# A change to a kernel

A Trainium2 kernel in raw Bass for eight cores. Each change is traced through the code before it is run; then its result is given, and at the end why.

## The inputs

From the reference program:

~~~python
D_MODEL = 2048
BATCH = 2
SEQ = 4096
DEPTH = 2
DEC_BATCH = 16
DEC_SEQ = 32
PAST_LEN = 1024
CHUNK = 64
N_MIXERS = 2
N_CONV_LAYERS = (DEPTH + N_MIXERS - 1) // N_MIXERS
N_ATTN_LAYERS = DEPTH // N_MIXERS
CONV_K = 31
N_HEADS = 32
N_KV_HEADS = 4
HEAD_DIM = 64
GROUP = N_HEADS // N_KV_HEADS
WINDOW = 128
N_BUCKETS = 32
MAX_DISTANCE = 128
D_FF = 5632
FFN_K = 3
EPS = 1e-6
NEG_INF = -1e30
ATTN_SCALE = HEAD_DIM ** -0.5
def setup_inputs(seed: int = 0) -> dict:
    key = jax.random.key(seed)
    ks = iter(jax.random.split(key, 40))
    D = D_MODEL
    win_cache = min(WINDOW, PAST_LEN)
    def nrm(shape, scale):
        return jax.random.normal(next(ks), shape, jnp.float32) * scale
    return {
        "x_prompt": nrm((BATCH, SEQ, D), 1.0),
        "x_sample": nrm((DEC_BATCH, DEC_SEQ, D), 1.0),
        "c_prompt": nrm((BATCH, D), 1.0),
        "c_sample": nrm((DEC_BATCH, D), 1.0),
        "cache_conv": nrm((N_CONV_LAYERS, DEC_BATCH, CONV_K - 1, D), 0.5),
        "cache_k": nrm((N_ATTN_LAYERS, DEC_BATCH, win_cache, N_KV_HEADS, HEAD_DIM), 1.0),
        "cache_v": nrm((N_ATTN_LAYERS, DEC_BATCH, win_cache, N_KV_HEADS, HEAD_DIM), 1.0),
        "cache_ffn": nrm((DEPTH, DEC_BATCH, FFN_K - 1, D_FF), 1.0),
        "w_mod": nrm((DEPTH, D, 6 * D), 0.5 * D ** -0.5),
        "b_mod": nrm((DEPTH, 6 * D), 0.02),
        "g_norm": 1.0 + nrm((DEPTH, 4, D), 0.05),
        "conv_w_in": nrm((N_CONV_LAYERS, D, 2 * D), D ** -0.5),
        "conv_b_in": nrm((N_CONV_LAYERS, 2 * D), 0.02),
        "conv_w_dw": nrm((N_CONV_LAYERS, CONV_K, D), CONV_K ** -0.5),
        "conv_b_dw": nrm((N_CONV_LAYERS, D), 0.02),
        "conv_ln_g": 1.0 + nrm((N_CONV_LAYERS, D), 0.05),
        "conv_ln_b": nrm((N_CONV_LAYERS, D), 0.02),
        "conv_w_out": nrm((N_CONV_LAYERS, D, D), D ** -0.5),
        "conv_b_out": nrm((N_CONV_LAYERS, D), 0.02),
        "attn_w_q": nrm((N_ATTN_LAYERS, D, N_HEADS * HEAD_DIM), D ** -0.5),
        "attn_w_k": nrm((N_ATTN_LAYERS, D, N_KV_HEADS * HEAD_DIM), D ** -0.5),
        "attn_w_v": nrm((N_ATTN_LAYERS, D, N_KV_HEADS * HEAD_DIM), D ** -0.5),
        "attn_w_o": nrm((N_ATTN_LAYERS, N_HEADS * HEAD_DIM, D), (N_HEADS * HEAD_DIM) ** -0.5),
        "attn_sinks": nrm((N_ATTN_LAYERS, N_HEADS), 0.5),
        "rel_bias": nrm((N_BUCKETS, N_HEADS), 0.3),
        "ffn_w_up": nrm((DEPTH, D, 2 * D_FF), D ** -0.5),
        "ffn_w_dw": nrm((DEPTH, FFN_K, D_FF), FFN_K ** -0.5),
        "ffn_b_dw": nrm((DEPTH, D_FF), 0.02),
        "ffn_w_down": nrm((DEPTH, D_FF, D), D_FF ** -0.5),
    }
~~~

## The kernel

This version passes the check below. Parts that the changes do not touch are left out, as marked.

~~~python
from contextlib import ExitStack
import numpy as np
import concourse.bass as bass
import concourse.mybir as mybir
from concourse.bass_utils import run_bass_kernel_spmd
F32 = mybir.dt.float32
BF16 = mybir.dt.bfloat16
AF = mybir.ActivationFunctionType
ALU = mybir.AluOpType
D = 2048
NCH = 16
DFF = 5632
# ... lines 13 to 25 left out
MODG = {"start": [(0, b, b + 1) for p in range(8) for b in (8 + p, p)], "conv": [(0, 16, 40)], "ffn0": [(0, 40, 48), (1, 0, 40)], "ffn1": [(1, 40, 48)]}
# ... lines 27 to 39 left out
    def up(self, step, by=1):
        self.n += by
        self.at[step] = self.n
        return self.sem, by
# ... lines 44 to 47 left out
def _pv_layout():
    off = {}
    n = 0
    for name, cols in [("gnorm", 8 * 16), ("bmod", 2 * 96), ("cbin", 32), ("cwdw", 512), ("eye", 32), ("cbdw", 16),
# ... lines 52 to 56 left out
PVO, NV = _pv_layout()
# ... lines 58 to 113 left out
class Prog:
# ... lines 115 to 120 left out
    def dram(self):
        nc = self.nc
        I = lambda n, s: nc.dram_tensor(n, s, F32, kind="ExternalInput").ap()
# ... lines 124 to 126 left out
        self.cconv = I("cconv", [128, NCH, 2, 30])
        self.ck = I("ck", [128, 2, 2, 128])
        self.cv = I("cv", [128, 2, 256])
# ... lines 130 to 150 left out
    def alloc(self, ctx):
# ... lines 152 to 157 left out
        self.PV = sb("PV", [128, NV], F32)
# ... lines 159 to 162 left out
        self.SQ = [sb(f"SQ{i}", [128, 480], BF16) for i in range(NSQ)]
# ... lines 164 to 177 left out
        if ph == "in":
            a, b = W0[t]
            o, n = RO[0][t], b - a
        else:
            a, b = STEP[ph][2][t]
            o, n = RO[STEP[ph][0]][t], b - a
        x = self.R[:, o:o + 16 * n].rearrange("p (c t) -> p c t", c=NCH)
        o += 16 * n
        row = [self.R[:, o + k * n:o + (k + 1) * n] for k in range(5 if ph == "in" else 8)]
        if ph == "in":
            return x, [], row[0:4], None, row[4]
        return x, row[0:4], row[4:6] + row[0:2], row[6], row[7]
    def z(self, t):
        a, b = RT[0][t]
        o, n = RO[0][t] + 16 * (b - a), b - a
        return self.Rb[:, 2 * o:2 * o + NCH * n].rearrange("p (c t) -> p c t", c=NCH)
    def conv_mem(self):
        R, Rb = self.R, self.Rb
        o = RO[0][0]
        self.XC, self.WD, self.UB, self.SIG = [], [], [], []
        for i in range(2):
            self.XC.append(Rb[:, 2 * o:2 * o + 4 * XW].rearrange("p (i t) -> p i t", i=4)); o += 2 * XW
        for i in range(2):
            self.WD.append(Rb[:, 2 * o:2 * o + 1024].rearrange("p (g m) -> p g m", m=32)); o += 512
        assert o <= RO[0][0] + 16 * 448
        o = RO[0][1]
        for i in range(2):
# ... lines 205 to 210 stand in the diff
        o = RO[0][2]
        w = T - 30
        self.S1, self.S2, self.MU = [R[:, o + k * w:o + (k + 1) * w] for k in range(3)]; o += 3 * w
        self.A = [R[:, o + k * 450:o + (k + 1) * 450] for k in range(3)]; o += 3 * 450
        self.ONESF = R[:, o:o + 128]; o += 128
        assert o <= RO[0][2] + 16 * 448
    def attn_mem(self):
        R, Rb = self.R, self.Rb
        o = 0
        def f32(n):
            nonlocal o
            v = R[:, o:o + n]
            o += n
            return v
        def b16(n):
            nonlocal o
            v = Rb[:, 2 * o:2 * o + n]
            o += (n + 1) // 2
            return v
        def queries(n):
            return b16(8 * n * 128).rearrange("p (c n q) -> p c n q", c=8, n=n)
        self.Q = [queries(5), queries(6), None]
        self.KSTATE = f32(2 * 128).rearrange("p (k t) -> p k t", k=2)
        self.KSNEW = f32(2 * 2 * 32).rearrange("p (k s t) -> p k s t", k=2, s=2)
        o = 16 * (RT[1][0][1] - RT[1][0][0])
        self.KT = b16(2 * 1280).rearrange("p (k t) -> p k t", k=2)
        self.V = b16(10 * 256).rearrange("p (j f) -> p j f", j=10)
# ... lines 238 to 253 left out
        self.S = [f32(4 * 194).rearrange("p (j c k) -> p j c k", j=2, c=2) for _ in range(4)]
# ... lines 255 to 278 left out
    def signals(self, ctx):
        for n in ("mm",
                  "sq",
                  "ev",
                  "root",
                  "hn",
                  "sg",
                  "zz",
                  "gel",
                  "ex",
                  "rstd",
                  "tn",
                  "res",
                  "modv",
                  "dg",
                  "u",
                  "ln",
                  "gc",
                  "hid",
                  "bt",
                  "kv",
                  "sb",
                  "mx",
                  "den",
                  "pt",
                  "pn",
                  "oo",
                  "d_be", "d_bw", "d_bt", "d_bs",
# ... lines 307 to 313 stand in the diff
                               None if self.counted is None else self.counted[n])
    def note(self, key):
        return self.notes[key] if self.known is None and key in self.notes else (self.known or {}).get(key, 0)
    def weight_plan(self):
        L = []
        def mods(stage, step=0, steps=1):
            for layer, b in _share(_mod_blocks(stage), step, steps):
                L.append((("mod", layer, b), self.w_mod[layer, b]))
        for p in range(8):
            mods("start", p, 8)
            if p == 0:
                L.append((("in", 0), self.w_in[0]))
# ... lines 326 to 332 stand in the diff
            if layer == 1:
                L.append((("k", 0), self.w_k[0]))
                L.append((("v", 0), self.w_v[0]))
                for b in range(8):
                    L.append((("q", b), self.w_q[b]))
                for b in range(8):
                    L.append((("o", b), self.w_o[b]))
            for j in range(NJ):
                L.append((("up", layer, j), self.w_up[layer, j]))
                if j >= HEAD:
                    mods(("ffn0", "ffn1")[layer], j - HEAD, NJ - HEAD)
            for i in range(NCH):
                for hh in range(2):
                    L.append((("down", layer, i, hh), self.w_down[layer, i, hh]))
        self.plan, self.plan_ix = [], {}
        seen, spans, was = {"u": 0, "d": 0}, [], None
        for k, (name, src) in enumerate(L):
            kind, size, n = ("d", 2816, 7) if name[0] == "down" else ("u", 4096, 5)
            if k == 17:
                seen[kind] = 0
            if was is not None and was != kind:
                seen[kind] = min(range(n), key=lambda s: max(
                    kk for kk in range(k) if spans[kk][0] < (s + 1) * size and spans[kk][1] > s * size))
            if name == ("in", 0):
                i = 4
            elif k < 17:
                i = seen[kind] % 4
# ... lines 360 to 369 left out
    def pvc(self, name, col):
        o = PVO[name] + col
        return self.PV[:, o:o + 1]
    def pe(self, h):
        S, PS = self.sigs, self.PS
        mm, ev = S["mm"], S["ev"]
# ... lines 376 to 401 left out
        def add_squares(ph, kind, t, c, w):
            if c == 0:
                take(("st", ph, kind, t), (S["root"], (kind, ph, t)), STB[t])
            h.wait_ge(*S["sq"]((ph, kind, t, c)))
            q = self.note(("sq", ph, kind, t, c))
            acc(("st", ph, kind, t, c), PS[STB[t]][:, 0:w], [(self.ONES[:, :], self.SQ[q][:, 0:w])], c == 0, c == NCH - 1)
# ... lines 408 to 412 left out
        def mods(stage, step=0, steps=1):
            for layer, b in _share(_mod_blocks(stage), step, steps):
                k, wt = weights(("mod", layer, b))
                at = _mod_blocks(stage).index((layer, b))
                bi = MODB
                if stage == "start":
                    p = at // 2
                    bi = (4, 7)[p % 2]
                    if at % 2 == 0:
                        take(("mod", stage, p), (S["modv"], ("start", p)), bi)
                elif at == 0:
                    take(("mod", stage), (S["modv"], ("evac", stage)), MODB)
                for jj in range(2):
                    o = 3 * (2 * at + jj)
                    acc(("mod", layer, 2 * b + jj), PS[bi][:, o:o + 3],
                        [(wt[:, c, jj * 128:(jj + 1) * 128], self.SCB[:, c, :]) for c in range(NCH)])
                self.notes["last", k] = ("mod", layer, 2 * b + 1)
        def conv(c):
            X, WD = self.XC[c % 2], self.WD[c % 2]
            h.wait_ge(*S["dg"](c))
            h.wait_ge(*S[f"xc{c % 2}"]((c, 15)))
            for n, (a, b) in enumerate(CVT):
                bi = take(("cv", c, n), (ev, ("cv", c, n)))
                for g in range(8):
                    for i in range(4):
                        x = h.matmul(PS[bi][32 * i:32 * i + 32, 0:b - a], lhsT=WD[:, i * 8 + g, :],
                                     rhs=X[:, i, a + 4 * g:b + 4 * g], start=(g == 0), stop=(g == 7))
                x.then_inc(*mm.up(("cv", c, n)))
# ... lines 441 to 510 left out
        def up(layer, j, t):
            a, b = FT[layer][t]
            ph = ("out", "o")[layer]
            k, wt = weights(("up", layer, j))
            np2 = b - a + 2
            bg = take(("g", layer, j, t), (ev, ("g", layer, j, t)))
            acc(("g", layer, j, t), PS[bg][:, 0:np2], [(wt[:, c, 0:128], self.hh(layer, t)[:, c, :]) for c in range(NCH)])
            if j < HEAD and t == 1:
                x_squares(ph, 2, {2: 12, 3: 16}[j])
            bv = take(("v", layer, j, t), (S["hid"], (layer, j, t)))
            acc(("v", layer, j, t), PS[bv][:, 0:b - a],
                [(wt[:, c, 128:256], self.hh(layer, t, a, b)[:, c, :]) for c in range(NCH)])
            if t == 2:
                self.notes["last", k] = ("v", layer, j, t)
        def ffn(layer):
# ... lines 526 to 531 left out
            for j in range(HEAD, NJ):
                for t in range(3):
                    up(layer, j, t)
                mods(("ffn0", "ffn1")[layer], j - HEAD, NJ - HEAD)
# ... lines 536 to 624 left out
        def scores(u):
# ... lines 626 to 629 left out
            if jobs == (17,):
                h.wait_ge(*S["pl"]("ks"))
# ... lines 632 to 664 left out
        def weighted(u):
# ... lines 666 to 668 left out
            if u == 0:
                h.wait_ge(*S["pl"]("vz"))
# ... lines 671 to 707 left out
        h.wait_ge(*S["pl"]("ones"))
# ... lines 709 to 717 left out
                    if p == 0:
                        freed = (S["sg"], (0, t)) if what == "g" else (S["u"], ("u", 0, t) if t < 2 else ("us", 0))
                        take(key, freed)
                    bi = self.notes["bank", key]
                    for kk in (2 * p, 2 * p + 1):
                        x = h.matmul(PS[bi][:, 0:b - a], lhsT=wt[:, kk, o:o + 128], rhs=self.h0(t)[:, kk, :],
                                     start=(kk == 0), stop=(kk == NCH - 1))
                    if p == 7:
                        x.then_inc(*mm.up(key))
            self.notes["last", k] = key
        for t in range(3):
            x_squares("in", t, NCH)
        h.wait_ge(*S["zz"]("scb"))
        use([0, 1, 2, 3, 5, 6])
        for p in range(8):
            mods("start", p, 8)
            if p > 0:
                first_rows(p - 1)
        first_rows(7)
        use([0, 1, 2, 3, 5, 6, 7])
        mods("conv", 0, NCH)
        for c in range(1, NCH):
            k, wt = weights(("in", c))
            for t, (a, b) in enumerate(W0):
                bg = take(("g", c, t), (S["sg"], (c, t)))
                acc(("g", c, t), PS[bg][:, 0:b - a], [(wt[:, kk, 128:256], self.h0(t)[:, kk, :]) for kk in range(NCH)])
# ... lines 744 to 751 stand in the diff
            lo, hi = a - 30, b - 30
            bi = take(("lsum", t), (S["ln"], ("mu", t)))
            h.wait_ge(*S["pl"](("acc", NCH - 2, t)))
            h.wait_ge(*ev(("cv", NCH - 1, t)))
            sq = self.SQ[self.note(("sq", "ln", NCH - 1, t))][:, 0:b - a]
            acc(("lsum", t), PS[bi][:, 0:b - a], [(self.ONESF, self.S1[:, lo:hi]), (self.ONES[:, :], self.z(t)[:, NCH - 1, :])])
            bi = take(("lsq", t), (S["ln"], ("var", t)))
            acc(("lsq", t), PS[bi][:, 0:b - a], [(self.ONESF, self.S2[:, lo:hi]), (self.ONES[:, :], sq)])
        use(range(5))
        proj("out", lambda t, c: self.z(t)[:, c, :], lambda t: S["zz"]((t, NCH - 1)))
        ffn(0)
        attn_proj()
        attention()
        ffn(1)
    def queries(self, b, ii, t, n):
        return self.Q[t][:, (2 * b + ii) % 8, n - (0, 5, 11)[t], :]
    def heads_out(self, b, lo, hi):
        if b < 4:
            return self.O0[:, 2 * b:2 * b + 2, lo - 222:hi - 222]
        t = [n for n in range(3) if RT[1][n][0] <= lo < RT[1][n][1]][0]
        return self.hh(1, t, lo, hi)[:, 2 * b:2 * b + 2, :]
    def act(self, h):
        S, PS = self.sigs, self.PS
        mm, ev, sq = S["mm"], S["ev"], S["sq"]
        ring = {"q": 0, "old": [None] * NSQ}
        done = {}
        def bank(key):
            return PS[self.note(("bank", key))]
        def next_sq(key, taken):
# ... lines 781 to 786 left out
            return self.SQ[q]
        def x_squares(ph, t, n):
            x = self.tile(ph, t)[0]
            w = x.shape[2]
            for c in range(done.get(("x", ph, t), 0), n):
                buf = next_sq((ph, "x", t, c), ("mm", ("st", ph, "x", t, c)))
# ... lines 793 to 798 left out
        def root(ph, kind, t):
            out = self.tile(ph, t)[3 if kind == "p" else 4]
            h.wait_ge(*mm(("st", ph, kind, t, NCH - 1)))
            h.activation(out=out, in_=PS[STB[t]][:, 0:out.shape[1]], func=AF.Sqrt, scale=1.0 / D, bias=EPS
                         ).then_inc(*S["root"].up((kind, ph, t)))
        def norm(ph, t, n):
# ... lines 805 to 811 left out
            TN = self.tile(ph, t)[2]
# ... lines 813 to 828 left out
        def output(ph, i, t, bias):
# ... lines 830 to 839 left out
            buf = next_sq((ph, "p", t, i), ("mm", ("st", ph, "p", t, i)))
# ... lines 841 to 866 left out
        def gate_out(layer, j, t):
            g, gs, _, npc = self.gate(layer, t)
            h.wait_ge(*mm(("g", layer, j, t)))
            if j:
                h.wait_ge(*S["gc"]((layer, j - 1, t)))
                if t == 2:
                    h.wait_ge(*S["pl"](("fst", layer, j - 1)))
# ... lines 874 to 878 left out
        def gelu(layer, j, t):
            cv = self.gate(layer, t)[2]
            h.wait_ge(*S["gc"]((layer, j, t)))
            h.activation(out=cv, in_=cv, func=AF.Gelu_apprx_tanh).then_inc(*S["gel"].up((layer, j, t)))
        def ffn(layer):
# ... lines 884 to 909 left out
            h.wait_ge(*S["pl"](("fst", layer, NJ - 1)))
# ... lines 911 to 926 left out
        def conv_out(c):
            bias = self.pvc("cbdw", c)
            for t, (a, b) in enumerate(CVT):
                z = self.z(t)[:, c, :]
                src = bank(("cv", c, t))
                npc = min(b, TP) - a
                h.wait_ge(*mm(("cv", c, t)))
                if (c, t) == (12, 0):
                    h.wait_ge(*S["d_bw"]("bd"))
                h.activation(out=z[:, 0:npc], in_=src[:, 0:npc], func=AF.Identity, bias=bias)
                buf = next_sq(("ln", c, t), ("pl", ("acc", c, t)) if c < NCH - 1 else ("mm", ("lsq", t)))
                if t == 2:
                    new = src[:, npc:npc + 124].rearrange("p (s t) -> p s t", s=2)[:, :, 30:62]
                    h.activation(out=z[:, npc:npc + 64].rearrange("p (s t) -> p s t", s=2), in_=new, func=AF.Identity, bias=bias)
                    h.activation(out=buf[:, npc:npc + 64].rearrange("p (s t) -> p s t", s=2), in_=new, func=AF.Square, bias=bias)
                h.activation(out=buf[:, 0:npc], in_=src[:, 0:npc], func=AF.Square, bias=bias).then_inc(*ev.up(("cv", c, t)))
        def query(i, t):
# ... lines 944 to 947 left out
            h.wait_ge(*S["pl"](("q0", t)))
            h.activation(out=out[0:64, :, 0:64], in_=src[0:64], func=AF.Copy, scale=0.125)
            h.activation(out=out[64:128, :, 64:128], in_=src[64:128], func=AF.Copy, scale=0.125).then_inc(*ev.up(("q", i, t)))
        def softmax(u):
            _, _, _, jobs = ATTN[u]
            rows, nm, den = self.S[u % 4], self.NM[u % 4], self.DEN[u % 4]
            h.wait_ge(*S["mx"](u))
            for j, n in enumerate(jobs):
                lo = 32 if n == 17 else 0
                for ii in range(2):
                    g = 2 * j + ii
                    x = h.activation(out=rows[:, j, ii, lo:193], in_=rows[:, j, ii, lo:193], func=AF.Exp,
                                     bias=nm[:, g:g + 1], accum_out=den[:, g:g + 1])
            x.then_inc(*S["ex"].up(u))
        h.wait_ge(*S["d_pv"]("pv"))
        cT = self.PV[:, PVO["cT"]:PVO["cT"] + 48].rearrange("p (s c) -> p c s", s=3)
        h.activation(out=self.SCB[:, :, :], in_=cT, func=AF.Silu).then_inc(*S["zz"].up("scb"))
        for t in range(3):
            x_squares("in", t, NCH)
            root("in", "x", t)
        for p in range(8):
            for t in range(3):
                norm("in", t, 2 * p + 2)
        n = 0
        for c in range(NCH):
            for t, (a, b) in enumerate(W0):
                h.wait_ge(*mm(("g", c, t)))
                if n >= 2:
                    pc, pt = divmod(n - 2, 3)
                    h.wait_ge(*S["u"](("u", pc, pt) if pt < 2 else ("us", pc)))
# ... lines 978 to 984 stand in the diff
            h.wait_ge(*mm(("lsum", t)))
            h.activation(out=self.MU[:, a - 30:b - 30], in_=bank(("lsum", t))[:, 0:b - a], func=AF.Copy, scale=1.0 / D
                         ).then_inc(*S["ln"].up(("mu", t)))
        for t, (a, b) in enumerate(RT[0]):
            h.wait_ge(*S["ln"](("var", t)))
            h.activation(out=self.S2[:, a - 30:b - 30], in_=self.S1[:, a - 30:b - 30], func=AF.Sqrt, bias=EPS
                         ).then_inc(*S["root"].up(("ln", t)))
        silu(0, NCH)
        h.wait_ge(*S["d_out"]("ust"))
        proj("out", "cbout")
        ffn(0)
        h.wait_ge(*S["d_rs"](("down0", 0)))
        for t, (a, b) in enumerate(FT[0]):
            if t == 0:
                x_squares("down0", 1, NCH)
                root("down0", "x", 1)
            for kk in range(2):
                h.wait_ge(*mm(("k", kk, t)))
                h.activation(out=self.KT[:, kk, a - KEY0:b - KEY0], in_=bank(("k", kk, t))[:, 0:b - a], func=AF.Copy
                             ).then_inc(*ev.up(("k", kk, t)))
                if t == 1:
                    x_squares("down0", 2, [4, 7][kk])
            for v, j in enumerate(VJ[t]):
                h.wait_ge(*mm(("vt", j)))
                m = 128 if j < 9 else 64
                h.activation(out=self.V[0:m, j, :], in_=bank(("vt", j))[0:m, 0:256], func=AF.Copy).then_inc(*ev.up(("vt", j)))
# ... lines 1011 to 1014 left out
            if t == 2:
                h.wait_ge(*S["d_rs"](("down0", 1)))
# ... lines 1017 to 1028 left out
        h.wait_ge(*S["d_rs"](("down0", 2)))
        for u in range(len(ATTN)):
# ... lines 1031 to 1033 left out
            for n in _between(OFILL, u):
                if n == 0:
                    h.wait_ge(*S["d_out"](("vss1", 1)))
# ... lines 1037 to 1039 left out
    def dve(self, h):
        S, PS = self.sigs, self.PS
        mm, ev = S["mm"], S["ev"]
# ... lines 1043 to 1045 left out
        def rstd(ph, kind, t):
            st = self.tile(ph, t)[3 if kind == "p" else 4]
            h.wait_ge(*S["root"]((kind, ph, t)))
            h.reciprocal(out=st, in_=st).then_inc(*S["rstd"].up((kind, ph, t)))
        def norm(ph, t, n):
            x, _, TN, _, st = self.tile(ph, t)
            for c in range(done.get(("n", ph, t), 0), n):
# ... lines 1053 to 1056 left out
                h.tensor_tensor(out=TN[c % 4], in0=x[:, c, :], in1=st, op=ALU.mult).then_inc(*S["tn"].up((ph, t, c)))
            done["n", ph, t] = max(n, done.get(("n", ph, t), 0))
        def resid(ph, t, n):
            layer, kg, tiles, _ = STEP[ph]
            a, b = tiles[t]
            x, XS, _, st, _ = self.tile(ph, t)
# ... lines 1063 to 1068 left out
            for c in range(first, n + 1):
                if c < n:
                    for (lo, hi, s) in _seq_pieces(a, b):
                        y = h.scalar_tensor_tensor(out=x[:, c, lo - a:hi - a], in0=src[:, c, lo - a:hi - a],
                                                   scalar=self.DER[:, layer, kg, c, s:s + 1], in1=st[:, lo - a:hi - a],
                                                   op0=ALU.mult, op1=ALU.mult)
# ... lines 1075 to 1082 left out
        def derive(layer, which, gidx, kder, is_gate):
            g = self.PV[:, PVO["gnorm"] + (layer * 4 + gidx) * 16: PVO["gnorm"] + (layer * 4 + gidx + 1) * 16]
            gb = g.unsqueeze(2).broadcast_to([128, NCH, 3])
            src = self.MODT[:, layer, which * 16:(which + 1) * 16, :]
            dst = self.DER[:, layer, kder, :, :]
            if is_gate:
                x = h.tensor_tensor(out=dst, in0=src, in1=gb, op=ALU.mult)
            else:
                x = h.scalar_tensor_tensor(out=dst, in0=src, scalar=1.0, in1=gb, op0=ALU.add, op1=ALU.mult)
            x.then_inc(*S["modv"].up(("der", layer, kder)))
        def evac_mod(stage):
            at = 0
            h.wait_ge(*mm(("mod", MODG[stage][-1][0], 2 * MODG[stage][-1][2] - 1)))
            for layer, b0, b1 in MODG[stage]:
                lo, n = 2 * b0, 2 * (b1 - b0)
                o = PVO["bmod"] + layer * 96 + lo
                x = h.tensor_tensor(out=self.MODT[:, layer, lo:lo + n, :],
                                    in0=PS[MODB][:, at * 3:(at + n) * 3].rearrange("p (j s) -> p j s", s=3),
                                    in1=self.PV[:, o:o + n].unsqueeze(2).broadcast_to([128, n, 3]), op=ALU.add)
# ... lines 1102 to 1104 left out
        def gate_conv(layer, j, t):
            g, gs, cv, npc = self.gate(layer, t)
            gc = S["gc"]
            wo = PVO["fwdw"] + layer * 3 * NJ
            wk = [self.PV[:, wo + k * NJ + j: wo + k * NJ + j + 1] for k in range(3)]
            bo = self.PV[:, PVO["fbdw"] + layer * NJ + j: PVO["fbdw"] + layer * NJ + j + 1]
            h.wait_ge(*ev(("g", layer, j, t)))
            if t == 0:
                o = 222 - FT[layer][0][0] + 2
                h.tensor_scalar(out=g[:, o:o + 2], in0=g[:, o:o + 2], scalar1=self.pvc("hm", 0), scalar2=None, op0=ALU.mult
                                ).then_inc(*gc.up((layer, j, "hm")))
                h.wait_ge(*gc((layer, j, "hm")))
            parts = [([g[:, k:k + npc] for k in range(3)], cv[:, 0:npc])]
            if t == 2:
                h.wait_ge(*S["pl"](("pre", layer, j)))
                parts.append(([gs[:, :, k:k + 32] for k in range(3)], cv[:, npc:npc + 64].rearrange("p (s t) -> p s t", s=2)))
            if j:
                h.wait_ge(*S["hid"]((layer, j - 1, t)))
            for src, dst in parts:
                x = h.tensor_scalar(out=dst, in0=src[0], scalar1=wk[0], scalar2=bo, op0=ALU.mult, op1=ALU.add)
            x.then_inc(*gc.up((layer, j, t, 0)))
            h.wait_ge(*gc((layer, j, t, 0)))
            for src, dst in parts:
                x = h.scalar_tensor_tensor(out=dst, in0=src[1], scalar=wk[1], in1=dst, op0=ALU.mult, op1=ALU.add)
            x.then_inc(*gc.up((layer, j, t, 1)))
            h.wait_ge(*gc((layer, j, t, 1)))
            for src, dst in parts:
                x = h.scalar_tensor_tensor(out=dst, in0=src[2], scalar=wk[2], in1=dst, op0=ALU.mult, op1=ALU.add)
            x.then_inc(*gc.up((layer, j, t)))
        def hidden(layer, j, t):
            _, _, cv, _ = self.gate(layer, t)
            w = FT[layer][t][1] - FT[layer][t][0]
            if j == 0:
                h.wait_ge(*S["d_rs"]((("out", "o")[layer], t)))
            h.wait_ge(*S["gel"]((layer, j, t)))
            h.wait_ge(*mm(("v", layer, j, t)))
            h.tensor_tensor(out=self.hid(layer, t, j), in0=cv, in1=bank(("v", layer, j, t))[:, 0:w], op=ALU.mult
# ... lines 1142 to 1176 left out
            evac_mod(("ffn0", "ffn1")[layer])
            if layer == 0:
                derive(0, 5, 3, 3, True)
                derive(1, 1, 0, 0, False)
                derive(1, 2, 1, 1, True)
                derive(1, 4, 2, 2, False)
            else:
                derive(1, 5, 3, 3, True)
        h.wait_ge(*mm("be"))
        h.tensor_copy(out=self.BE[0:32, 0:255], in_=bank("be")[0:32, 0:255]).then_inc(*S["bt"].up("be"))
        h.wait_ge(*S["d_pv"]("pv"))
        for t in range(3):
            rstd("in", "x", t)
        ob = PVO["bmod"]
        for p in range(8):
            h.wait_ge(*mm(("mod", 0, 2 * p + 1)))
            for n, lo in ((2 * p, 16 + 2 * p), (2 * p + 1, 2 * p)):
                x = h.tensor_tensor(out=self.MODT[:, 0, lo:lo + 2, :],
                                    in0=PS[(4, 7)[p % 2]][:, 6 * n:6 * n + 6].rearrange("p (j s) -> p j s", s=3),
                                    in1=self.PV[:, ob + lo:ob + lo + 2].unsqueeze(2).broadcast_to([128, 2, 3]), op=ALU.add)
            x.then_inc(*S["modv"].up(("start", p)))
            h.wait_ge(*S["modv"](("start", p)))
            g = self.PV[:, PVO["gnorm"] + 2 * p:PVO["gnorm"] + 2 * p + 2].unsqueeze(2).broadcast_to([128, 2, 3])
            h.scalar_tensor_tensor(out=self.DER[:, 0, 0, 2 * p:2 * p + 2, :], in0=self.MODT[:, 0, 16 + 2 * p:18 + 2 * p, :], scalar=1.0,
                                   in1=g, op0=ALU.add, op1=ALU.mult).then_inc(*S["modv"].up(("first", p)))
            for t in range(3):
                norm("in", t, 2 * p + 2)
# ... lines 1204 to 1214 stand in the diff
            for t, (a, b) in enumerate(W0):
                src = bank(("a", c, t))
                sig = self.SIG[(c * 3 + t) % 2]
                pb = min(b, TP)
                h.wait_ge(*mm(("a", c, t)))
                h.wait_ge(*S["sg"]((c, t)))
                h.scalar_tensor_tensor(out=U[:, 30 + a:30 + pb], in0=src[:, 0:pb - a], scalar=self.pvc("cbin", c), in1=sig[:, 0:pb - a],
                                       op0=ALU.add, op1=ALU.mult).then_inc(*u.up(("u", c, t)))
                if b > TP:
                    ps3 = src[:, TP - a:T - a].rearrange("p (s t) -> p s t", s=2)
                    sg3 = sig[:, TP - a:T - a].rearrange("p (s t) -> p s t", s=2)
                    h.scalar_tensor_tensor(out=samp[:, :, 30:62], in0=ps3, scalar=self.pvc("cbin", c), in1=sg3, op0=ALU.add, op1=ALU.mult)
                    h.scalar_tensor_tensor(out=self.USTATE[:, c, 0:30], in0=src[:, 1218 - a:TP - a], scalar=self.pvc("cbin", c),
                                           in1=sig[:, 1218 - a:TP - a], op0=ALU.add, op1=ALU.mult)
                    h.scalar_tensor_tensor(out=self.USTATE[:, c, 30:90].rearrange("p (s t) -> p s t", s=2), in0=ps3[:, :, 2:32],
                                           scalar=self.pvc("cbin", c), in1=sg3[:, :, 2:32], op0=ALU.add, op1=ALU.mult
                                           ).then_inc(*u.up(("us", c)))
# ... lines 1232 to 1237 stand in the diff
        ln = S["ln"]
        for t, (a, b) in enumerate(RT[0]):
            mu, var = self.MU[:, a - 30:b - 30], self.S1[:, a - 30:b - 30]
            h.wait_ge(*ln(("mu", t)))
            h.tensor_tensor(out=var, in0=mu, in1=mu, op=ALU.mult).then_inc(*ln.up(("mu2", t)))
            h.wait_ge(*mm(("lsq", t)))
            h.wait_ge(*ln(("mu2", t)))
            h.scalar_tensor_tensor(out=var, in0=bank(("lsq", t))[:, 0:b - a], scalar=1.0 / D, in1=var,
                                   op0=ALU.mult, op1=ALU.subtract).then_inc(*ln.up(("var", t)))
        for t, (a, b) in enumerate(RT[0]):
            w = b - a
            mu, z, rstd_t = self.MU[:, a - 30:b - 30], self.z(t), self.S2[:, a - 30:b - 30]
            h.wait_ge(*S["root"](("ln", t)))
            h.reciprocal(out=rstd_t, in_=rstd_t).then_inc(*ln.up(("r", t)))
            h.wait_ge(*ln(("r", t)))
            for c in range(NCH + 1):
                if c < NCH:
                    n = NCH * t + c
                    if n >= 3:
                        h.wait_ge(*S["zz"](divmod(n - 3, NCH)))
                    h.tensor_tensor(out=self.A[n % 3][:, 0:w], in0=z[:, c, :], in1=mu, op=ALU.subtract).then_inc(*ln.up(("d", t, c)))
                if c > 0:
                    A = self.A[(NCH * t + c - 1) % 3][:, 0:w]
                    h.wait_ge(*ln(("d", t, c - 1)))
                    h.tensor_tensor(out=A, in0=A, in1=rstd_t, op=ALU.mult).then_inc(*ln.up(("y", t, c - 1)))
        ffn(0)
# ... lines 1264 to 1267 left out
        h.tensor_scalar(out=self.KM[0:1, :], in0=self.PV[0:1, PVO["hm"]:PVO["hm"] + 1], scalar1=-1.0, scalar2=30000.0,
                        op0=ALU.add, op1=ALU.mult).then_inc(*bt.up("km"))
        h.wait_ge(*S["hn"](("down0", 1, NCH - 1)))
        h.wait_ge(*S["d_rs"](("down0", 1)))
# ... lines 1272 to 1278 left out
        for i in range(4):
            h.tensor_copy(out=self.ID[32 * i:32 * i + 32, 32 * i:32 * i + 32],
                          in_=self.PV[32 * i:32 * i + 32, PVO["eye"]:PVO["eye"] + 32])
        h.tensor_scalar(out=self.MR[0:1, :, :], in0=self.MR[0:1, :, :], scalar1=self.KM[0:1, 0:1], scalar2=None, op0=ALU.mult
# ... lines 1283 to 1293 left out
        h.wait_ge(*S["d_rs"](("down0", 2)))
# ... lines 1295 to 1323 left out
        def maximum(u):
            m, lo = len(ATTN[u][3]), 32 if ATTN[u][3] == (17,) else 0
            h.wait_ge(*S["sb"]((u, m - 1)))
            h.wait_ge(*S["pl"](("sink", u)))
# ... lines 1328 to 1354 left out
    def pool(self, h):
        S, mm, pl = self.sigs, self.sigs["mm"], self.sigs["pl"]
# ... lines 1357 to 1367 left out
        def mods(stage, step=0, steps=1):
            for layer, b in _share(_mod_blocks(stage), step, steps):
                loads_to(("mod", layer, b))
        def ffn(layer):
            g, gs, _, npc = self.gate(layer, 2)
            for j in range(NJ):
                loads_to(("up", layer, j))
                if j == 0:
                    h.wait_ge(*S["hn"]((("out", "o")[layer], 2, NCH - 1)))
                    h.wait_ge(*S["d_cf"]("cf"))
                else:
                    h.wait_ge(*S["gc"]((layer, j - 1, 2)))
                h.tensor_copy(out=gs[:, :, 0:2], in_=self.CFFN[:, layer, j, :, :]).then_inc(*pl.up(("pre", layer, j)))
                h.wait_ge(*S["ev"](("g", layer, j, 2)))
                if layer == 1 and j == 0:
                    h.wait_ge(*S["d_out"]("fst0"))
                h.tensor_copy(out=self.FST[:, j, 0:2], in_=g[:, npc:npc + 2])
                h.wait_ge(*pl(("pre", layer, j)))
                h.tensor_copy(out=self.FST[:, j, 2:6].rearrange("p (s t) -> p s t", s=2), in_=gs[:, :, 32:34]
                              ).then_inc(*pl.up(("fst", layer, j)))
                if j >= HEAD:
                    mods(("ffn0", "ffn1")[layer], j - HEAD, NJ - HEAD)
            for i in range(NCH):
                for hh in range(2):
                    loads_to(("down", layer, i, hh), 6)
        def sums(c):
            for t, (a, b) in enumerate(RT[0]):
                s1, s2 = self.S1[:, a - 30:b - 30], self.S2[:, a - 30:b - 30]
                h.wait_ge(*S["ev"](("cv", c, t)))
                sq = self.SQ[self.note(("sq", "ln", c, t))][:, 0:b - a]
                if c == 0:
                    h.tensor_copy(out=s1, in_=self.z(t)[:, c, :])
                    h.tensor_copy(out=s2, in_=sq).then_inc(*pl.up(("acc", c, t)))
                else:
                    h.wait_ge(*pl(("acc", c - 1, t)))
                    h.tensor_tensor(out=s1, in0=s1, in1=self.z(t)[:, c, :], op=ALU.add)
                    h.tensor_tensor(out=s2, in0=s2, in1=sq, op=ALU.add).then_inc(*pl.up(("acc", c, t)))
        h.memset(self.ONES[:, :], 1.0).then_inc(*pl.up("ones"))
        h.wait_ge(*S["d_x1"](3))
        mods("start")
        loads_to(("in", 0))
        h.wait_ge(*S["tn"](("in", 2, NCH - 1)))
        h.memset(self.ONESF, 1.0)
# ... lines 1411 to 1425 stand in the diff
        loads_to(("out", 0))
        sums(14)
        for b in range(8):
            loads_to(("out", b))
        ffn(0)
        loads_to(("k", 0))
        for t in range(2):
            h.wait_ge(*S["d_rs"](("down0", t)))
            h.wait_ge(*S["hn"](("down0", t, NCH - 1)))
            if t == 0:
                for q in range(2):
                    h.memset(self.Q[q], 0.0).then_inc(*pl.up(("q0", q)))
        h.memset(self.Q[2], 0.0).then_inc(*pl.up(("q0", 2)))
        h.memset(self.VE, 0.0)
        h.memset(self.VO, 0.0).then_inc(*pl.up("v0"))
        loads_to(("v", 0))
        loads_to(("q", 0))
        h.wait_ge(*S["ev"](("vt", 9)))
        h.wait_ge(*pl("v0"))
        h.tensor_copy(out=self.VE[0:64, :, :], in_=self.V[0:64, :, :]).then_inc(*pl.up("ve"))
        h.wait_ge(*pl("ve"))
        h.tensor_copy(out=self.VO[64:128, :, :], in_=self.V[64:128, 0:9, :]).then_inc(*pl.up("vz"))
        h.wait_ge(*S["d_ak"]("ak"))
        h.wait_ge(*S["d_rs"](("down0", 2)))
        h.wait_ge(*S["hn"](("down0", 2, NCH - 1)))
        h.wait_ge(*pl("vz"))
        h.tensor_copy(out=self.KS[:, :, :, 0:128], in_=self.CK[:, :, :, :])
        h.tensor_copy(out=self.VSC[:, :, :], in_=self.CVI[:, :, :])
        h.tensor_copy(out=self.KS[:, :, :, 128:160], in_=self.KT[:, :, TP - KEY0:T - KEY0].rearrange("p k (s t) -> p k s t", s=2)
                      ).then_inc(*pl.up("ks"))
        def sink(u):
            b = ATTN[u][2]
            return h.tensor_copy(out=self.S[u % 4][:, :, :, 192],
                                 in_=self.PV[:, PVO["sink"] + 2 * b:PVO["sink"] + 2 * b + 2].unsqueeze(1).broadcast_to([128, 2, 2]))
        for u in range(4):
            sink(u).then_inc(*pl.up(("sink", u)))
        for u in range(len(ATTN)):
# ... lines 1463 to 1467 left out
            h.tensor_tensor(out=self.P[u % 3][:, 0:m, :, lo:192], in0=self.S[u % 4][:, 0:m, :, lo:192],
                            in1=self.DEN[u % 4][:, 0:2 * m].rearrange("p (j c) -> p j c", c=2).unsqueeze(3).broadcast_to([128, m, 2, 192 - lo]),
                            op=ALU.mult).then_inc(*S["pn"].up(u))
            if u + 4 < len(ATTN):
                sink(u + 4).then_inc(*pl.up(("sink", u + 4)))
# ... lines 1473 to 1478 left out
    def sp(self, h):
        S, mm = self.sigs, self.sigs["mm"]
        out = S["d_out"]
        def old_rows(ph, t):
# ... lines 1483 to 1485 left out
            XS = self.tile(ph, t)[1]
# ... lines 1487 to 1495 left out
        def step(ph):
            for t, (a, b) in enumerate(STEP[ph][2]):
                if ph == "down0" and t == 2:
                    h.wait_ge(*S["hn"]((ph, 0, NCH - 1)))
                    h.wait_ge(*S["d_rs"]((ph, 0)))
                    key_bias(0)
                old_rows(ph, t)
                h.wait_ge(*S["res"]((ph, t, NCH - 1)))
                h.dma_start(out=self.rs[ph][:, NCH * a:NCH * b].rearrange("p (c t) -> p c t", c=NCH), in_=self.tile(ph, t)[0]
                            ).then_inc(*S["d_rs"].up((ph, t), 16))
        def key_bias(kk):
            h.wait_ge(*S["d_bw"]("bd"))
            for f in range(2):
                src = bass.AP(self.bd.tensor, (16 * f + 8 * kk) * 64 * 256 + 63, [[255, 64], [64 * 256, 8], [1, 192]])
                h.dma_start(out=self.BT[64 * f:64 * f + 64, :, :], in_=src).then_inc(*S["d_bt"].up((kk, f), 16))
        def sample_bias(kk):
            for f in range(2):
                for s in range(2):
                    src = bass.AP(self.bd.tensor, (16 * f + 8 * kk) * 64 * 256 + 63, [[255, 32], [64 * 256, 8], [1, 160]])
                    o = 64 * f + 32 * s
                    h.dma_start(out=self.BS[o:o + 32, :, :], in_=src).then_inc(*S["d_bs"].up((kk, 2 * f + s), 16))
        h.dma_start(out=self.PV[:, :], in_=self.pvec).then_inc(*S["d_pv"].up("pv", 16))
        h.dma_start(out=self.EB[0:32, :], in_=self.ebase).then_inc(*S["d_be"].up("eb", 16))
        h.dma_start(out=self.RB[0:32, :], in_=self.relb).then_inc(*S["d_be"].up("rb", 16))
        for t, (a, b) in enumerate(W0):
            x, w = self.tile("in", t)[0], b - a
            for q in range(4):
                h.dma_start(out=x[:, 4 * q:4 * q + 4, :],
# ... lines 1524 to 1529 stand in the diff
            h.wait_ge(*S["u"](("hm", c)))
            h.wait_ge(*S["pl"](("samp", c)))
            if c >= 2:
                h.wait_ge(*mm(("cv", c - 2, 2)))
            U, X = self.UB[c % 2], self.XC[c % 2]
            for i in range(4):
                for j in range(4):
                    h.dma_start(out=X[32 * j:32 * j + 32, i, :], in_=U[32 * i:32 * i + 32, j:j + XW]
                                ).then_inc(*S[f"xc{c % 2}"].up((c, 4 * i + j), 16))
            if c == 2:
                h.wait_ge(*S["bt"]("be"))
                h.dma_start(out=self.bd[:, :, 0:255], in_=self.BE[0:32, 0:255].unsqueeze(1).broadcast_to([32, 64, 255])
                            ).then_inc(*S["d_bw"].up("bd", 16))
        h.wait_ge(*S["u"](("us", NCH - 1)))
        h.dma_start(out=self.o_ust, in_=self.USTATE[:, :, :]).then_inc(*out.up("ust", 16))
        step("out")
        h.wait_ge(*S["pl"](("fst", 0, NJ - 1)))
        h.dma_start(out=self.o_fst[:, 0, :, :], in_=self.FST[:, :, :]).then_inc(*out.up("fst0", 16))
        step("down0")
        h.wait_ge(*S["hn"](("down0", 1, NCH - 1)))
        h.wait_ge(*S["d_rs"](("down0", 1)))
        sample_bias(0)
        h.wait_ge(*S["hn"](("down0", 2, NCH - 1)))
        h.wait_ge(*S["d_rs"](("down0", 2)))
        h.dma_start(out=self.CK[:, :, :, :], in_=self.ck).then_inc(*S["d_ak"].up("ck", 16))
        h.dma_start(out=self.CVI[:, :, :], in_=self.cv).then_inc(*S["d_ak"].up("ak", 16))
        h.wait_ge(*S["d_ak"]("ak"))
# ... lines 1557 to 1575 left out
        h.wait_ge(*S["pl"](("fst", 1, NJ - 1)))
# ... lines 1577 to 1656 left out
def _prep_core(inp, core):
# ... lines 1658 to 1661 left out
    X = np.zeros((T, D), np.float32)
# ... lines 1663 to 1670 left out
    def put(name, arr):
        arr = np.asarray(arr, np.float32).reshape(128, -1)
        pv[:, PVO[name]:PVO[name] + arr.shape[1]] = arr
# ... lines 1674 to 1678 left out
    put("cwdw", w.reshape(8, 4, NCH, 4, 32).transpose(1, 4, 2, 3, 0))
    put("eye", np.tile(np.eye(32, dtype=np.float32), (4, 1)))
# ... lines 1681 to 1688 left out
    pv[:, PVO["hm"]] = 1.0 if seg > 0 else 0.0
# ... lines 1690 to 1696 left out
    cc = f("cache_conv")[0, 2 * core:2 * core + 2]
    m["cconv"] = np.ascontiguousarray(cc.reshape(2, 30, NCH, 128).transpose(3, 2, 0, 1))
    ck = f("cache_k")[0, 2 * core:2 * core + 2]
    m["ck"] = np.ascontiguousarray(ck.reshape(2, 128, 2, 128).transpose(3, 2, 0, 1))
    cv = f("cache_v")[0, 2 * core:2 * core + 2]
    m["cv"] = np.ascontiguousarray(cv.reshape(2, 128, 256).transpose(1, 0, 2))
# ... lines 1703 to 1754 left out
~~~

## The check

Each version is built for the chip and then run in the instruction-level simulator with its race detector on. The run must end, and the outputs must be finite and agree with the reference within bounds. A version can fail by a data race, a semaphore race, a deadlock, NaN or inf, wrong values, a read of memory that it has not written, or a refusal by the build. The simulator fills memory that was never written with NaN and refuses most reads of bytes that still belong to an earlier tile. The race detector takes semaphore waits and drains, with what follows from them, as order. Queue order serves between TensorE's matmuls and transposes, except in the row-tile case below; on another engine it does not order a compute instruction's write after an earlier compute instruction's read, whatever the distance. It also counts as data races, when nothing orders them, two engines on one PSUM bank and 32-partition quadrant, reads included; two matmuls from different row tiles of one tiling mode into one bank and quadrant; and two Pool instructions in which different Q7 cores both read or both write the same 16 partitions, the cores being counted from each operand's start partition. A wait on an engine's compute instruction covers its earlier compute instructions. Most reads of SBUF or PSUM bytes last written under another tensor's name are refused, padding included.

## Change 1, to the kernel above

~~~diff
--- before.py
+++ after.py
@@ -205,6 +205,7 @@
             self.UB.append(Rb[:, 2 * o:2 * o + UW]); o += UW // 2
         for i in range(2):
             self.SIG.append(R[:, o:o + 512]); o += 512
+        self.CC01 = self.SQ[1][:, 0:240].bitcast(F32).rearrange("p (c s t) -> p c s t", c=2, s=2)
         self.USTATE = R[:, o:o + NCH * 90].rearrange("p (c t) -> p c t", c=NCH); o += NCH * 90
         self.CCONV = R[:, o:o + NCH * 60].rearrange("p (c s t) -> p c s t", c=NCH, s=2); o += NCH * 60
         assert o <= RO[0][1] + 16 * 384
@@ -307,7 +308,7 @@
                   "pl",
                   "wu0", "wu1", "wu2", "wu3", "wu4",
                   "wd0", "wd1", "wd2", "wd3", "wd4", "wd5", "wd6",
-                  "d_pv", "d_x0", "d_x1", "d_x2", "d_cf", "d_cc", "d_ak", "d_rs", "d_out",
+                  "d_pv", "d_x0", "d_x1", "d_x2", "d_cf", "d_c1", "d_cc", "d_ak", "d_rs", "d_out",
                   "xc0", "xc1",
                   "xs0", "xs1", "xs2", "xs3"):
             self.sigs[n] = Sig(ctx.enter_context(self.nc.semaphore(n)),
@@ -326,7 +327,10 @@
         for c in range(NCH):
             if c > 0:
                 L.append((("in", c), self.w_in[c]))
-            mods("conv", c, NCH)
+            if c == 2:
+                mods("conv", 1, NCH)
+            if c != 1:
+                mods("conv", c, NCH)
         for b in range(8):
             L.append((("out", b), self.w_out[b]))
         for layer in range(2):
@@ -744,8 +748,12 @@
                 ba = take(("a", c, t), (S["u"], ("u", c, t) if t < 2 else ("us", c)))
                 acc(("a", c, t), PS[ba][:, 0:b - a], [(wt[:, kk, 0:128], self.h0(t)[:, kk, :]) for kk in range(NCH)])
             self.notes["last", k] = ("a", c, t)
-            conv(c - 1)
-            mods("conv", c, NCH)
+            if c == 2:
+                conv(0)
+                mods("conv", 1, NCH)
+            if c >= 2:
+                conv(c - 1)
+                mods("conv", c, NCH)
         conv(NCH - 1)
         use(range(8))
         for t, (a, b) in enumerate(RT[0]):
@@ -978,7 +986,9 @@
                 h.activation(out=self.SIG[n % 2][:, 0:b - a], in_=bank(("g", c, t))[:, 0:b - a], func=AF.Sigmoid,
                              bias=self.pvc("cbin", 16 + c)).then_inc(*S["sg"].up((c, t)))
                 n += 1
-            if c > 0:
+            if c == 2:
+                conv_out(0)
+            if c >= 2:
                 conv_out(c - 1)
         conv_out(NCH - 1)
         for t, (a, b) in enumerate(RT[0]):
@@ -1204,11 +1214,6 @@
         u = S["u"]
         for c in range(NCH):
             if c >= 2:
-                h.wait_ge(*mm(("cv", c - 2, 2)))
-            taps = self.PV[:, PVO["cwdw"] + 32 * c:PVO["cwdw"] + 32 * (c + 1)].unsqueeze(2).broadcast_to([128, 32, 32])
-            eye = self.PV[:, PVO["eye"]:PVO["eye"] + 32].unsqueeze(1).broadcast_to([128, 32, 32])
-            h.tensor_tensor(out=self.WD[c % 2][:, :, :], in0=taps, in1=eye, op=ALU.mult).then_inc(*S["dg"].up(c))
-            if c >= 2:
                 h.wait_ge(*S[f"xc{c % 2}"]((c - 2, 15)))
             U = self.UB[c % 2]
             samp = U[:, 30 + TP:30 + TP + 124].rearrange("p (s t) -> p s t", s=2)
@@ -1232,6 +1237,11 @@
             h.wait_ge(*u(("u", c, 0)))
             h.tensor_scalar(out=U[:, 30 + 194:30 + 224], in0=U[:, 30 + 194:30 + 224], scalar1=self.pvc("hm", 0), scalar2=None,
                             op0=ALU.mult).then_inc(*u.up(("hm", c)))
+            if c >= 2:
+                h.wait_ge(*mm(("cv", c - 2, 2)))
+            taps = self.PV[:, PVO["cwdw"] + 32 * c:PVO["cwdw"] + 32 * (c + 1)].unsqueeze(2).broadcast_to([128, 32, 32])
+            eye = self.PV[:, PVO["eye"]:PVO["eye"] + 32].unsqueeze(1).broadcast_to([128, 32, 32])
+            h.tensor_tensor(out=self.WD[c % 2][:, :, :], in0=taps, in1=eye, op=ALU.mult).then_inc(*S["dg"].up(c))
         evac_mod("conv")
         derive(0, 2, 1, 1, True)
         derive(0, 4, 2, 2, False)
@@ -1411,15 +1421,21 @@
         for i in range(2):
             h.memset(self.UB[i][:, 0:30], 0.0)
             h.memset(self.UB[i][:, UW - 2:UW], 0.0)
-        h.wait_ge(*S["d_cc"]("cc"))
+        h.wait_ge(*S["d_c1"]("c01"))
         for c in range(NCH):
             if c > 0:
                 loads_to(("in", c))
             if c >= 2:
                 h.wait_ge(*S[f"xc{c % 2}"]((c - 2, 15)))
             samp = self.UB[c % 2][:, 30 + TP:30 + TP + 124].rearrange("p (s t) -> p s t", s=2)
-            h.tensor_copy(out=samp[:, :, 0:30], in_=self.CCONV[:, c, :, :]).then_inc(*pl.up(("samp", c)))
-            mods("conv", c, NCH)
+            if c == 2:
+                h.wait_ge(*S["d_cc"]("cc"))
+            past = self.CC01[:, c, :, :] if c < 2 else self.CCONV[:, c, :, :]
+            h.tensor_copy(out=samp[:, :, 0:30], in_=past).then_inc(*pl.up(("samp", c)))
+            if c == 2:
+                mods("conv", 1, NCH)
+            if c != 1:
+                mods("conv", c, NCH)
             if c >= 2:
                 sums(c - 2)
         h.wait_ge(*S["xc1"]((NCH - 1, 15)))
@@ -1524,6 +1540,8 @@
                             in_=self.xin[:, NCH * a + 4 * q * w:NCH * a + 4 * (q + 1) * w].rearrange("p (c t) -> p c t", c=4)
                             ).then_inc(*S[f"d_x{t}"].up(q, 16))
         h.dma_start(out=self.CFFN[:, :, :, :, :], in_=self.cffn).then_inc(*S["d_cf"].up("cf", 16))
+        h.wait_ge(*mm(("st", "in", "x", 2, NCH - 1)))
+        h.dma_start(out=self.CC01, in_=self.cconv[:, 0:2, :, :]).then_inc(*S["d_c1"].up("c01", 16))
         h.wait_ge(*S["tn"](("in", 1, NCH - 1)))
         h.dma_start(out=self.CCONV[:, :, :, :], in_=self.cconv).then_inc(*S["d_cc"].up("cc", 16))
         for c in range(NCH):
~~~

### Trace

1. The diff, hunk by hunk.
   - `conv_mem`: new view `CC01` of `SQ[1][:, 0:240]`, bitcast to fp32.
   - `signals`: new semaphore `d_c1`.
   - `weight_plan`: the mod blocks of step 1 move after `("in", 2)`.
   - `pe`: `conv(0)` and step-1 mods move from trip c=1 to trip c=2.
   - `act`: `conv_out(0)` moves from trip 1 to trip 2.
   - `dve`: the WD product and its wait on `("cv", c - 2, 2)` move behind `("hm", c)`.
   - `pool`: `d_c1` replaces `d_cc` before the loop; `d_cc` is awaited at c=2; `samp` reads `CC01` for c<2; step-1 mod loads move to c=2.
   - `sp`: one DMA into `CC01` after the last input square-sum matmul.

2. The shape of `CC01`. 240 bf16 elements are 480 bytes, hence 120 fp32. The rearrange gives c=2, s=2, t=30, and 2·2·30 = 120. The source `self.cconv[:, 0:2, :, :]` is [128, 2, 2, 30] in F32, so the DMA casts nothing and SP may issue it. SQ rows hold 480 elements, so the view is inside. The view derives from the SQ tensor itself, so no other tensor name appears. No SBUF is added.

3. Does the DMA overwrite squares that the PE still needs? Input squares are written by `x_squares("in", t, NCH)` for t=0..2, 48 in all. SP executes `h.wait_ge(*mm(("st", "in", "x", 2, NCH - 1)))`, the last of the 48 matmuls. That matmul waited for the last square, and matmuls complete in program order, as the Trainium skill's TensorE page states. All SQ reads and writes of the input phase precede the DMA. No cycle forms: the `d_x` and `d_pv` loads are issued earlier on SP.

4. Who writes the bytes before Pool reads them? Pool waits `d_c1` at `"c01"`, increment 16, the full count of a single DMA on its own semaphore. Trips c=0 and c=1 read `CC01[:, 0]` and `CC01[:, 1]`. From c=2, `h.wait_ge(*S["d_cc"]("cc"))` stands before `past = self.CCONV[...]`. Pool reads SBUF only. These reads are initialised.

5. What next writes SQ[1], and is it after both Pool reads? The writers are the ACT squares in `conv_out`, through `next_sq(("ln", c, t), ...)`. For `conv_out(0)`, ACT waits `mm(("cv", 0, t))`; PE waits `xc0 (0, 15)`; SP waited `pl(("samp", 0))`. The read for c=0 is covered. For `samp` 1 that chain gives nothing. ACT's sigmoids of c=2 wait for `u` up to (2, 0), and of the copies' semaphores DVE waits only `xc0 (0, 15)` there. Weight DMAs do not prove completion of an earlier Pool read. So a square of `conv_out(0)` landing in SQ[1] would be an unordered write.

6. Which slot do those squares take? The ring begins with `"q": 0` and `"old": [None] * NSQ`; 48 squares pass before `("ln", 0, 0)`. The stepping lines and the value of NSQ are left out. If the ring steps by one, the first slot is 48 mod NSQ. NSQ of 3, 4, 6 or 8 gives slots 0, 1, 2 (with 3 or more buffers), so SQ[1] at `("ln", 0, 1)`. NSQ of 5 gives 3, 4, 0 for c=0, then SQ[1] at `("ln", 1, 0)`. In that case the write waits `mm(("cv", 1, 0))`, hence `xc1 (1, 15)`, hence `pl(("samp", 1))`, and is ordered. The printed lines fix neither case. The choice of index 1 agrees with 5 buffers, where slot 0 would be taken by `conv_out(0)` and slot 1 is the first it leaves alone.

7. The new DVE order. At c=0, `U` is written, then `hm` 0, then `WD[0]`. PE waits `dg` 0 before `conv(0)`, so the producer is awaited. At c=2, `WD[0]` is rewritten after `mm(("cv", 0, 2))`, so the old taps have been read. The removed earlier wait also preceded the write of `UB[c % 2]`, but `xc0 (0, 15)` still guards that: 16 DMAs of 16 end at 256 for trip 0, and all have read `UB[0]`. WD lies over the old input rows; writing it later only adds waits on `a(0, t)`, which follow normalisation. This closes.

8. Deadlock at trip 2. PE runs g and a of c=2, `conv(0)`, mods 1, `conv(1)`, mods 2. DVE produces `us` 2 and `hm` 2 before waiting `cv(0, 2)`, so ACT's sigmoid waits are met. `conv(0)` needs `dg` 0 and `xc0`, both from trip 0. Of the 7 banks in `use([0, 1, 2, 3, 5, 6, 7])`, those `conv(0)` takes are released through `sg` and `u`. SP trip 1 needs `hm` 1 and `samp` 1, neither depending on `conv(0)`; SP trip 2 waits `cv(0, 2)`. Nothing circular is printed.

9. Weight order. The plan now reads in 1, in 2, mods 1, mods 2, in 3. PE consumes in that order: trip 1 takes only in 1, trip 2 takes in 2, mods 1, mods 2. Pool requests the same. 24 blocks over 16 steps would give one block at step 0 and two at step 1 under an even floor split. Pool's `sums(0)` follows the mods 2 requests; mods 1 on PE needs only `conv(0)`, not `sums(0)`. The look-ahead lines are left out, but the order agrees on all three sides. The k<17 placement ends at `("in", 0)`, before the move.

10. The tail and the SQ release. `conv_out` runs for 0 and 1 at c=2, then c−1 each trip, then 15: the order of increments on `ev` is unchanged. `sums(0)` at Pool c=2 waits `ev(("cv", 0, t))`, which ACT gives before `conv_out(1)` can need a buffer freed by `acc`. At c=15 nothing differs on PE, ACT, Pool or SP. All 16 chunks of convolution and all mod steps run once, so `mods` notes and `evac_mod("conv")` see the full set.

11. Values. `CC01` holds the same source elements as `CCONV` chunks 0 and 1, in the same [c, s, t] order. The convolution arithmetic is unchanged.

12. Weighing. The riskiest access is ACT's reuse of SQ[1] against Pool's `samp` 1 read. On a five-slot ring it is closed by `h.wait_ge(*S["pl"](("samp", c)))` on SP ahead of the `xc1` copies; on a ring that reaches slot 1 within `conv_out(0)` it would be a data race. Everything else closes on printed lines. The forecast is a pass, with a data race as the chief alternative.

Verdict before the run: it passes the check (chance of passing: 62 in 100).

### Result

The version passed the check.

## Why change 1 passed

A near version failed with a semaphore race:

~~~text
SemaphoreRace: Pool (I-37405) waits for semaphore $148 d_cc >= 16, which can be met by SP (I-39043) (incremented it to 16) and also by SP (I-39045) (incremented it to 32): on hardware the wait may pass after either.
~~~

From that version to this one:

~~~diff
--- before.py
+++ after.py
@@ -309,5 +309,5 @@
                   "wu0", "wu1", "wu2", "wu3", "wu4",
                   "wd0", "wd1", "wd2", "wd3", "wd4", "wd5", "wd6",
-                  "d_pv", "d_x0", "d_x1", "d_x2", "d_cf", "d_cc", "d_ak", "d_rs", "d_out",
+                  "d_pv", "d_x0", "d_x1", "d_x2", "d_cf", "d_c1", "d_cc", "d_ak", "d_rs", "d_out",
                   "xc0", "xc1",
                   "xs0", "xs1", "xs2", "xs3"):
@@ -1422,5 +1422,5 @@
             h.memset(self.UB[i][:, 0:30], 0.0)
             h.memset(self.UB[i][:, UW - 2:UW], 0.0)
-        h.wait_ge(*S["d_cc"]("c01"))
+        h.wait_ge(*S["d_c1"]("c01"))
         for c in range(NCH):
             if c > 0:
@@ -1542,5 +1542,5 @@
         h.dma_start(out=self.CFFN[:, :, :, :, :], in_=self.cffn).then_inc(*S["d_cf"].up("cf", 16))
         h.wait_ge(*mm(("st", "in", "x", 2, NCH - 1)))
-        h.dma_start(out=self.CC01, in_=self.cconv[:, 0:2, :, :]).then_inc(*S["d_cc"].up("c01", 16))
+        h.dma_start(out=self.CC01, in_=self.cconv[:, 0:2, :, :]).then_inc(*S["d_c1"].up("c01", 16))
         h.wait_ge(*S["tn"](("in", 1, NCH - 1)))
         h.dma_start(out=self.CCONV[:, :, :, :], in_=self.cconv).then_inc(*S["d_cc"].up("cc", 16))
~~~

The early history load into `CC01` could most easily have broken at its wait. It is a DMA that SP issues ahead of the full `CCONV` load, and nothing printed makes SP wait for the first to land before it issues the second. The Trainium skill's DMA page says completion is not FIFO per issuing engine, and that two DMAs in flight on one semaphore can fill each other's count.

The near version put both on `d_cc`. Its run reports Pool's wait `d_cc >= 16` as reachable by SP's increment to 16 and by the other, to 32: the wait for `"c01"` did not identify which load had landed. This version gives the first load its own semaphore, `h.wait_ge(*S["d_c1"]("c01"))` matching `S["d_c1"].up("c01", 16)`, so 16 can come from that DMA alone. `d_cc` again counts one DMA, awaited at `c == 2` before `CCONV` is read.

The bytes of `CC01` are free when written, because SP waits on `mm(("st", "in", "x", 2, NCH - 1))`. Their next use as a square buffer was ordered after Pool's second read, as the pass shows; the slot sequence is in left-out lines.

On a chip. No chip run of this version is shown, and a pass in the simulator leaves that open.

The trace in hindsight. The forecast was right. Step 4 carries the deciding point, "the full count of a single DMA on its own semaphore", though only in passing: it does not say that sharing `d_cc` would race, and step 12 names only the SQ reuse as the riskiest access. One sentence of step 9 is false: "The k<17 placement ends at `("in", 0)`". The plan appends `("in", 0)` at `p == 0`, among the start blocks, so those 17 entries end at the last start mod block; that still lies before the move, so the step's conclusion stands. Step 5's "So a square of `conv_out(0)` landing in SQ[1] would be an unordered write" is conditional; the pass settles that the detector found no such pair. Step 6 rests on left-out lines (NSQ and the ring's stepping) and offers five slots as a guess; 48 mod 5 is 3, so slots 3, 4, 0 hold for that guess. Step 9 relies on an assumed split in `_share`.

To carry over. When a change adds a DMA beside another on the same queue, check that each wait's count can be met only by the increments it counts: loads in flight together need separate semaphores unless each wait counts all of them.
